# A change to a kernel

A Trainium2 kernel in raw Bass. Each change is traced through the code before it is run; then its result is given, and at the end why.

## The inputs

From the reference program:

~~~python
D_MODEL = 1024
BATCH = 1
SEQ = 256
DEPTH = 1
D_FF = 2816
F_GROUPS = 4
F_GROUP_CH = 128
F_WIDTH = F_GROUPS * F_GROUP_CH
DA_HEADS = 4
DA_HEAD_DIM = 64
DA_V_DIM = 2 * DA_HEAD_DIM
QK_WIDTH = DA_HEADS * 2 * DA_HEAD_DIM
V_WIDTH = DA_HEADS * DA_V_DIM
GATE_WIDTH = 2 * D_MODEL
IN_WIDTH = F_WIDTH + 2 * QK_WIDTH + V_WIDTH + GATE_WIDTH
REL_BUCKETS = 32
REL_MAX_DIST = 128
Q_BLOCK = 128
NORM_EPS = 1e-6
SUBLN_EPS = 1e-5
DEPTH_2 = 2
CHUNK = 64
N_A_LAYERS = DEPTH_2 // 2
N_B_LAYERS = DEPTH_2 - N_A_LAYERS
A_WIDTH = 2 * D_MODEL
A_GROUP_LEN = 128
A_HEAD_CH = 128
A_HEADS = A_WIDTH // A_HEAD_CH
B_HEAD_DIM = 64
B_HEADS = D_MODEL // B_HEAD_DIM
B_WIDTH = B_HEADS * B_HEAD_DIM
B_PREV_CHUNKS = 8
B_BAND = (B_PREV_CHUNKS + 1) * CHUNK
B_LEFT_PAD = B_PREV_CHUNKS * CHUNK
REL_CLIP = 256
N_REL = 2 * REL_CLIP + 1
EPS = 1e-6
NEG_INF = -1e30
_drawn_inputs = setup_inputs
def setup_inputs(seed=0):
    out = dict(first_inputs(seed))
    for name, value in second_inputs(seed + 1).items():
        if name != "x":
            out[name + "_2"] = value
    return out
def setup_inputs(seed=0):
    import zlib
    import numpy as np
    out = dict(_drawn_inputs(seed))
    spreads = {}
    factors = {'ffn1_norm': 4.879,
     'mix_norm': 2.947,
     'lambda_k1': 8.0,
     'lambda_q2': 8.0,
     'subln_g': 7.006,
     'ffn2_norm': 6.946,
     'a_norm_g_2': 3.753,
     'a_ln_g_2': 8.0,
     'a_ln_b_2': 8.0,
     'kv_norm_g_2': 8.0,
     'b_norm_g_2': 8.0,
     'final_norm_g_2': 2.843}
    for name, (base, spread) in spreads.items():
        noise = np.random.default_rng([zlib.crc32(name.encode()), seed]).standard_normal(out[name].shape)
        drawn = base * np.exp(spread * noise) if base else spread * noise
        out[name] = __import__('jax').numpy.asarray(drawn.astype(out[name].dtype))
    for name, factor in factors.items():
        out[name] = (out[name] * factor).astype(out[name].dtype)
    return out
~~~

## The kernel

This version passes the check below. Parts that the changes do not touch are left out, as marked.

~~~python
from contextlib import ExitStack
import numpy as np
import concourse.bass as bass
from concourse import mybir
from concourse.alu_op_type import AluOpType as ALU
P = 128
TOK = 256
NT = TOK // P
D = 1024
KD = D // P
BC = 256
FF = 2816
NF = FF // BC
HEADS1, VDIM1, DH = 4, 128, 64
HEADS2 = 16
AW = 2048
CHUNK = 64
NREL2 = 513
LAMBDA_INIT = 0.2
NEG = -1e30
N_FROM = [1, 2, 3, 4, 5, 6, 7, 8, 12, 16, 23, 32, 46, 64, 91]
BUCKETS = list(range(15, -1, -1)) + list(range(17, 32))
STEPS = [1 - n for n in N_FROM[::-1]] + N_FROM
NSTEP = len(STEPS)
BLOCKS = []
# ... lines 26 to 42 left out
NTH = {b: n for n, b in enumerate(BLOCKS)}
NB = len(BLOCKS)
NRAW, NHL = 4, 4
LEAD = 3
# ... lines 47 to 52 left out
UNITS = [(0, 0), (0, 1), (1, 0), (1, 1), (2, 0), (2, 1), (3, 0), (4, 0), (3, 1), (4, 1),
         (5, 0), (5, 1), (6, 0), (6, 1), (7, 0), (7, 1)]
RS_COL = {("norm", g, t): (32 + 2 * g + t, 1) for g in (0, 1) for t in range(NT)}
# ... lines 56 to 59 left out
RS_ORDER = list(RS_COL)
GAINS = ["ffn1_norm", "mix_norm", "ffn2_norm", "final_norm", "a_norm_g_2", "kv_norm_g_2", "b_norm_g_2",
         "final_norm_g_2"]
def rows_done(g, t, half=1):
    return 2 * UNITS.index((g, t)) + half + 1
def squares_done(g, t):
    return 2 * [u for u in UNITS if u[0] != 6].index((g, t)) + 2
SEMS = {
# ... lines 68 to 76 left out
    "silu": "first gate (bank G) -> SA", "act_b": "second gate (bank U) -> SB", "h": "h in SBUF",
    "hh": "hi part of h", "hl": "lo part of h", "gated_f": "Fourier branch gated", "gated_o": "attention branch gated",
    "bias_pos": "positions, bucket table and steps loaded", "bias_rel": "steps of bias_prepare",
    "bias_dve": "VectorE's additions", "bias_mask": "VectorE's masks",
    "bias_tmp": "GpSimd's products", "bias_acc": "GpSimd's additions",
    "lam": "VectorE's steps of lambda", "lam_act": "exponentials of lambda",
    "m_q": "Q -> SBUF", "m_k": "K -> SBUF", "m_v": "V -> SBUF", "m_uf": "Fourier input -> SBUF",
    "m_s": "score banks", "m_add": "bias added", "m_max": "row maxima", "m_neg": "negated maxima",
# ... lines 85 to 101 left out
def build(nc, T, out):
    f32, f32r, i32, bf16 = mybir.dt.float32, mybir.dt.float32r, mybir.dt.int32, mybir.dt.bfloat16
    ACT, AX = mybir.ActivationFunctionType, mybir.AxisListType
    ctx = ExitStack()
    with ctx:
        KB = 1024
        cursor = [-(-nc.sbuf_base // 64) * 64]
        def at(name, cols, dt, offset):
            return nc.alloc_sbuf_tensor_at(name, [P, cols], dt, offset=offset)
        def region(size):
            cursor[0] += -(-size // 32) * 32
            assert cursor[0] <= nc.sbuf_usable_end
            return cursor[0] - -(-size // 32) * 32
        def sb(name, cols, dt=f32):
            return at(name, cols, dt, region(4 * cols))
        RAW = [sb(f"raw{s}", KD * BC) for s in range(NRAW)]
        HI = [sb(f"hi{s}", KD * BC, f32r) for s in range(NHL)]
        LO = [sb(f"lo{s}", KD * BC, f32r) for s in range(NHL)]
        X = sb("residual", NT * D)
        XN = sb("xn", NT * D)
        xn1 = cursor[0] - 4 * D
        HH_LAST, HL_LAST = at("h_hi_last", 512, f32r, xn1), at("h_lo_last", 512, f32r, xn1 + 2 * KB)
        XT = [sb("xT_hi", KD * TOK, f32r), sb("xT_lo", KD * TOK, f32r)]
        GAIN = [sb("gain0", D), sb("gain1", D)]
        SA, SB, H = sb("stage_a", 512), sb("stage_b", 512), sb("h", 512)
        HH, HL = sb("h_hi", 512, f32r), sb("h_lo", 512, f32r)
        IDENT = sb("ident", P)
        ZERO = at("zero", P, bf16, region(2 * P))
        ST = sb("stats", 112)
        HALF = sb("minus_half", 4)
        r0 = region(16 * KB)
        XK = [at("xTk_hi", KD * TOK, f32r, r0), at("xTk_lo", KD * TOK, f32r, r0 + 8 * KB)]
        FT = [at("fourierT_hi", 4 * TOK, f32r, r0), at("fourierT_lo", 4 * TOK, f32r, r0 + 4 * KB)]
        OT = [at("attnT_hi", 4 * TOK, f32r, r0 + 8 * KB), at("attnT_lo", 4 * TOK, f32r, r0 + 12 * KB)]
        VG = at("v_gelu", NT * AW, f32, r0)
        a0 = region(44 * KB)
        B1 = at("bias1", HEADS1 * NT * TOK, f32, a0)
        QT1, KT1 = at("qT1", 512, f32, a0 + 8 * KB), at("kT1", 512, f32, a0 + 10 * KB)
        V1 = [at("v1a", 512, f32, a0 + 12 * KB), at("v1b", 512, f32, a0 + 14 * KB)]
        UF = at("ufT", 512, f32, a0 + 16 * KB)
        CC = at("dft_ch", 256, f32, a0 + 18 * KB)
        CS = at("dft_tok", NT * 2 * TOK, f32, a0 + 19 * KB)
        PT1 = [at("attnT_a", 512, f32, a0 + 23 * KB), at("attnT_b", 512, f32, a0 + 25 * KB)]
        SUBG = at("subln", VDIM1, f32, a0 + 27 * KB)
        LQ = at("lambda_in", 4 * DH, f32, a0 + 27 * KB + 512)
        REL = at("rel", NT * TOK, f32, a0 + 29 * KB)
        BTMP = at("bias_step", 4 * 512, f32, a0 + 31 * KB)
        STAB = at("step_table", NSTEP * 5, f32, a0 + 39 * KB)
        RBI = at("rel_bias", 32 * HEADS1, f32, a0 + 39 * KB + 704)
        POS = at("positions", 3 * TOK + 8, i32, a0 + 40 * KB + 256)
        APAR = at("ln_slices", 3 * BC, f32, a0)
        WS = at("ws", 2 * P, f32, a0 + 3 * KB)
        WT = at("wsT", 2 * P, f32, a0 + 4 * KB)
        VN = at("v_norm", 512, f32, a0 + 5 * KB)
        VL = at("v_ln", 512, f32, a0 + 7 * KB)
        MX = at("mixed", 512, f32, a0 + 9 * KB)
        HB = at("bias2", HEADS2 * TOK, f32, a0)
        PTB = at("probsT1", 4 * 2 * P, f32, a0 + 16 * KB)
        G, U, M, R = [ctx.enter_context(nc.psum_tensor(n, [P, 512], f32)) for n in ("pG", "pU", "pM", "pR")]
        ACC = [ctx.enter_context(nc.psum_tensor(f"pAcc{i}", [P, 512], f32)) for i in range(4)]
        XBANK, XBANK_M = (G, U, M, R), (G, U, R, ACC[0])
        VSUM = ST[:, 96:112]
        S = {n: ctx.enter_context(nc.semaphore("s_" + n)) for n in SEMS}
        full = [ctx.enter_context(nc.semaphore(f"s_full{s}")) for s in range(NRAW)]
        def v3(ap, a):
            return ap.rearrange("p (a c) -> p a c", a=a)
        def fbc(ap, n):
            return ap.unsqueeze(2).broadcast_to([ap.shape[0], ap.shape[1], n])
        def cols_of(w, j):
            return w.rearrange("(k p) c -> p k c", p=P)[:, :, bass.ts(j, BC)]
        def rows_of(w, j):
            return w.rearrange("(n r p) c -> p n r c", r=2, p=P)[:, j, :, :]
        w_in, a_in, w_kv, w_qz = T["w_in"][0], T["a_w_in_2"][0], T["w_kv_2"], T["b_w_qz_2"][0]
        COLS = {("ffn1", "gate"): (T["ffn1_wg"][0], 0), ("ffn1", "up"): (T["ffn1_wu"][0], 0),
# ... lines 176 to 181 left out
        ROWS = {("ffn1", "down"): T["ffn1_wd"][0], ("gates", "wout"): T["w_out"][0], ("ffn2", "down"): T["ffn2_wd"][0],
# ... lines 183 to 198 left out
        def hi(act, n):
            if n < NB:
                act.wait_ge(full[n % NRAW], LANDED[n])
                if n >= NHL:
                    act.wait_ge(S["used"], n - NHL + 1)
                act.activation(HI[n % NHL][:, :], RAW[n % NRAW][:, :], ACT.Copy).then_inc(S["hi"], 1)
        def lo(dve, n):
            if n < NB:
                dve.wait_ge(S["hi"], n + 1)
                dve.tensor_tensor(LO[n % NHL][:, :], RAW[n % NRAW][:, :], HI[n % NHL][:, :].bitcast(f32),
                                  ALU.subtract).then_inc(S["lo"], 1)
        def load_gain(sp, n):
            w = T[GAINS[n]]
            w = w if len(w.shape) == 1 else w[0]
            if n > 1:
                sp.wait_ge(S["xn"], rows_done(n - 2, 1))
            sp.dma_start(GAIN[n % 2][:, :], w.partition_broadcast(P)).then_inc(S[f"gain{n % 2}"], 16)
# ... lines 216 to 228 left out
        def to_tokens(pe, n, bank, x, tiles=range(NT), half_way=0):
            wh, wl = v3(HI[n % NHL][:, :], KD), v3(LO[n % NHL][:, :], KD)
            for t in tiles:
                o = bank[:, t * BC:(t + 1) * BC]
                for k in range(KD):
                    if half_way and k == KD // 2:
                        pe.wait_ge(S["xt_lo"], half_way)
                    xh, xl = (v3(x[c][:, :], KD)[:, k, t * P:(t + 1) * P] for c in range(2))
                    pe.matmul(o, xh, wh[:, k, :], start=(k == 0), stop=False)
                    pe.matmul(o, xh, wl[:, k, :], start=False, stop=False)
                    end = pe.matmul(o, xl, wh[:, k, :], start=False, stop=(k == KD - 1))
            return end
        CONTRACT = {"ffn1": "down", "gates": "wout", "ffn2": "down", "gmlp": "aout", "chunk": "bout"}
        COUNT = {"ffn1": NF, "gates": 4, "ffn2": NF, "gmlp": 8, "chunk": 4}
        def h_parts(ph, i):
            return (HH_LAST, HL_LAST) if i == COUNT[ph] - 1 else (HH, HL)
        def contract(pe, ph, i, tiles=range(NT)):
# ... lines 246 to 263 left out
        def open_acc(pe):
            for b in ACC:
                pe.matmul(b[:, :], ZERO[:, :], ZERO[:, 0:1].broadcast_to([P, 512]), start=True, stop=False,
                          skip_group_check=True)
        def xt_bank(q, b):
            return (ACC if q == 5 else XBANK_M if q in (1, 4) else XBANK)[b]
        def transposes(pe, q, t):
            g = q if q < 3 else q + 1
            for half in range(2):
                b = 2 * t + half
                pe.wait_ge(S["xn"], rows_done(g, t, half))
                for k in range(4):
                    c = t * D + (4 * half + k) * P
                    end = pe.transpose(xt_bank(q, b)[:, k * P:(k + 1) * P], XN[:, c:c + P], IDENT[:, :])
                end.then_inc(S["xt_ps"], 1)
# ... lines 279 to 311 left out
        def m_dft1(pe, j):
            pe.wait_ge(S["m_uf"], j + 1)
            pe.wait_ge(S["const_in"], 16 * 7)
            pe.wait_ge(S["m_v"], j + 1)
            for t, bank in enumerate((M, R)):
                for g in range(2):
                    end = pe.matmul(bank[:, g * 256:(g + 1) * 256], UF[:, g * TOK + t * P:g * TOK + (t + 1) * P],
                                    CC[:, :], start=True, stop=True)
            end.then_inc(S["m_t1_ps"], 1)
        def m_dft2(pe, j):
            pe.wait_ge(S["m_t1a"], j + 1)
            pe.wait_ge(S["m_t1b"], j + 1)
            for g in range(2):
                for n in range(4):
                    t, c = n // 2, n % 2
                    end = pe.matmul(R[:, g * TOK:(g + 1) * TOK],
                                    (SA, SB)[t][:, g * 256 + c * P:g * 256 + (c + 1) * P],
                                    CS[:, (2 * t + c) * TOK:(2 * t + c + 1) * TOK], start=(n == 0), stop=(n == 3))
            end.then_inc(S["m_ft_ps"], 1)
        def m_pT(pe, j):
            for h in range(2):
                pe.wait_ge(S["m_attn"], 4 * j + 2 * h + 2)
                for qt in range(NT):
                    for kt in range(2):
                        end = pe.transpose(ACC[h][:, kt * TOK + qt * P:kt * TOK + (qt + 1) * P],
                                           XN[:, (2 * h + qt) * 512 + kt * P:(2 * h + qt) * 512 + (kt + 1) * P],
                                           IDENT[:, :])
                end.then_inc(S["m_pT_ps"], 1)
        PVB, OTB = (U, ACC[2]), (ACC[3], ACC[3])
        def m_pv(pe, j):
            pe.wait_ge(S["m_pT"], 2 * j + 2)
            pe.wait_ge(S["m_k"], 2)
            for qt in range(NT):
                for h in range(2):
                    for kt in range(2):
                        end = pe.matmul(PVB[j][:, (2 * qt + h) * P:(2 * qt + h + 1) * P],
                                        PT1[h][:, kt * TOK + qt * P:kt * TOK + (qt + 1) * P],
                                        V1[j][:, kt * BC + h * P:kt * BC + (h + 1) * P], start=(kt == 0), stop=(kt == 1))
            end.then_inc(S["m_pv"], 1)
        def m_oT(pe, j):
            pe.wait_ge(S["m_onn"], 4 * j + 4)
            if j:
                pe.wait_ge(S["m_oT_lo"], j)
            for qt in range(NT):
                for h in range(2):
                    end = pe.transpose(OTB[j][:, h * TOK + qt * P:h * TOK + (qt + 1) * P],
                                       H[:, (2 * qt + h) * P:(2 * qt + h + 1) * P], IDENT[:, :])
            end.then_inc(S["m_oT"], 1)
# ... lines 360 to 497 left out
        def b_pT(pe, i):
            pe.wait_ge(S["b_rcp"], i + 1)
            for bank, heads in ((G, (0, 1)), (U, (2, 3))):
                for c, h in enumerate(heads):
                    for kt in range(2):
                        end = pe.transpose(bank[:, (2 * c + kt) * P:(2 * c + kt + 1) * P],
                                           XN[:, h * TOK + kt * P:h * TOK + (kt + 1) * P], IDENT[:, :])
                end.then_inc(S["b_pT_ps"], 1)
            for h in range(4):
                end = pe.transpose(R[:, h * P:(h + 1) * P], XN[:, D + h * P:D + (h + 1) * P], IDENT[:, :])
            end.then_inc(S["b_pT_ps"], 1)
        def b_pv(pe, i):
            pe.wait_ge(S["b_pTa"], 2 * (i + 1))
            pe.wait_ge(S["b_pTb"], i + 1)
            for h in range(4):
                pe.matmul(R[:, h * DH:(h + 1) * DH], GAIN[0][:, 512 + h * P:512 + (h + 1) * P],
                          XN[:, 1536 + h * DH:1536 + (h + 1) * DH], start=True, stop=True)
                for kt in range(2):
                    end = pe.matmul(R[:, BC + h * DH:BC + (h + 1) * DH], PTB[:, (2 * h + kt) * P:(2 * h + kt + 1) * P],
                                    XN[:, 1536 + kt * BC + h * DH:1536 + kt * BC + (h + 1) * DH],
                                    start=(kt == 0), stop=(kt == 1))
            end.then_inc(S["b_pv"], 1)
        def b_ozT(pe, i):
            pe.wait_ge(S["b_ozz"], i + 1)
            for r in range(2):
                for qt in range(NT):
                    end = pe.transpose(R[:, r * TOK + qt * P:r * TOK + (qt + 1) * P],
                                       H[:, qt * BC + r * P:qt * BC + (r + 1) * P], IDENT[:, :])
            end.then_inc(S["b_ozT"], 1)
# ... lines 527 to 575 left out
        def half_row(t, c):
            return slice(t * D + c * 512, t * D + (c + 1) * 512)
        def square(act, g, t, c):
            act.activation(SA[:, :] if (t, c) == (1, 0) else XN[:, half_row(t, c)], X[:, half_row(t, c)], ACT.Square,
                           scale=D ** -0.5,
                           accum_out=ST[:, 4 * g + 2 * t + c:4 * g + 2 * t + c + 1]).then_inc(S["ssq"], 1)
        def variance(dve, g, t):
            dve.wait_ge(S["ssq"], squares_done(g, t))
            c = RS_COL["norm", g, t][0]
            k = 4 * g + 2 * t
            dve.tensor_scalar(ST[:, c:c + 1], ST[:, k:k + 1], ST[:, k + 1:k + 2], 1e-6, ALU.add,
                              ALU.add).then_inc(S["var"], 1)
        def power(pool, what):
            c, w = RS_COL[what]
            pool.wait_ge(S["var"], RS_ORDER.index(what) + 1)
            pool.tensor_tensor(ST[:, c:c + w], ST[:, c:c + w], HALF[:, 0:w], ALU.pow).then_inc(S["rsqrt"], 1)
        def rows(dve, g, t, dst, rstd_of=None):
            what = ("norm", g if rstd_of is None else rstd_of, t)
            c = RS_COL[what][0]
            dve.wait_ge(S["rsqrt"], RS_ORDER.index(what) + 1)
            dve.wait_ge(S[f"gain{g % 2}"], 16 * (g // 2 + 1))
            for n in range(2):
                dve.scalar_tensor_tensor(out=dst[:, half_row(t, n)], in0=X[:, half_row(t, n)], scalar=ST[:, c:c + 1],
                                         in1=GAIN[g % 2][:, n * 512:(n + 1) * 512], op0=ALU.mult,
                                         op1=ALU.mult).then_inc(S["xn"], 1)
        def add_acc(dve, t, c, scale):
            dve.scalar_tensor_tensor(out=X[:, half_row(t, c)], in0=ACC[2 * t + c][:, :], scalar=scale,
                                     in1=X[:, half_row(t, c)], op0=ALU.mult, op1=ALU.add).then_inc(S["res"], 1)
        def xt_dst(x, b):
            t, half = b // 2, b % 2
            return v3(x[:, :], KD)[:, 4 * half:4 * half + 4, t * P:(t + 1) * P]
        def xt_hi(act, q, x, b):
            act.wait_ge(S["xt_ps"], 4 * q + b + 1)
            act.activation(xt_dst(x[0], b), v3(xt_bank(q, b)[:, :], 4), ACT.Copy).then_inc(S["xt_hi"], 1)
        def xt_lo(dve, q, x, b):
            dve.wait_ge(S["xt_hi"], 4 * q + b + 1)
            dve.tensor_tensor(xt_dst(x[1], b), v3(xt_bank(q, b)[:, :], 4), xt_dst(x[0], b).bitcast(f32),
                              ALU.subtract).then_inc(S["xt_lo"], 1)
        def h_hi(act, ph, i):
            if 0 < i < COUNT[ph] - 1:
                act.wait_ge(S["used"], NTH[ph, CONTRACT[ph], i - 1] + 1)
            act.wait_ge(S["h"], H0[ph] + i + 1)
            act.activation(h_parts(ph, i)[0][:, :], H[:, :], ACT.Copy).then_inc(S["hh"], 1)
        def act_norm(act, r, g, q=None, x=None):
            for t, c in ((0, 0), (0, 1), (1, 0), (1, 1)):
                if q is not None and (t, c) == (1, 0):
                    xt_hi(act, q, x, 0)
                act.wait_ge(S["res"], 4 * r + 2 * t + c + 1)
                square(act, g, t, c)
            if q is not None:
                for b in range(1, 4):
                    xt_hi(act, q, x, b)
        def act_ffn(act, ph):
            for i in range(NF):
                n = NTH[ph, "gate", i]
                act.wait_ge(S["used"], n + 1)
                if H0[ph] + i:
                    act.wait_ge(S["h"], H0[ph] + i)
                act.activation(SA[:, :], G[:, :], ACT.Silu).then_inc(S["silu"], 1)
                hi(act, n + LEAD)
                if i in (0, NF - 1):
                    h_hi(act, ph, i)
                hi(act, n + 1 + LEAD)
                if i:
                    if i < NF - 1:
                        h_hi(act, ph, i)
                    hi(act, n + 2 + LEAD)
            hi(act, NTH[ph, "down", NF - 1] + LEAD)
        def m_softmax_act(act, j):
            for b in range(4):
                act.wait_ge(S["m_neg"], 2 * j + b // 2 + 1)
                for s in range(2):
                    o = XN[:, b * 512 + s * TOK:b * 512 + (s + 1) * TOK]
                    act.activation(o, o, ACT.Exp, bias=ST[:, 80 + 2 * b + s:81 + 2 * b + s],
                                   accum_out=ST[:, 88 + 2 * b + s:89 + 2 * b + s]).then_inc(S["m_exp"], 1)
        def t1_act(act, n):
            act.wait_ge(S["m_t1_ps"], n)
            act.activation(SA[:, :], M[:, :], ACT.Copy).then_inc(S["m_t1a"], 1)
            act.activation(SB[:, :], R[:, :], ACT.Copy).then_inc(S["m_t1b"], 1)
        def m_pT_act(act, j):
            if j:
                act.wait_ge(S["m_pv"], j)
            act.wait_ge(S["m_pT_ps"], 2 * j + 1)
            act.activation(PT1[0][:, :], ACC[0][:, :], ACT.Copy).then_inc(S["m_pT"], 1)
            act.wait_ge(S["m_pT_ps"], 2 * j + 2)
            act.activation(PT1[1][:, :], ACC[1][:, :], ACT.Copy).then_inc(S["m_pT"], 1)
        def ft_act(act, j):
            act.wait_ge(S["m_ft_ps"], j + 1)
            act.activation(FT[0][:, 2 * j * TOK:2 * (j + 1) * TOK], R[:, :], ACT.Copy).then_inc(S["m_ft_hi"], 1)
        def oT_act(act, j):
            act.wait_ge(S["m_oT"], j + 1)
            act.activation(OT[0][:, 2 * j * TOK:2 * (j + 1) * TOK], OTB[j][:, :], ACT.Copy).then_inc(S["m_oT_hi"], 1)
        def m_q_act(act, j):
            act.wait_ge(S["used"], NTH["mixin", "q", j] + 1)
            if j:
                act.wait_ge(S["m_s"], 4 * j)
            act.activation(QT1[:, :], G[:, :], ACT.Copy, scale=DH ** -0.5).then_inc(S["m_q"], 1)
        def m_k_act(act, j):
            act.wait_ge(S["used"], NTH["mixin", "k", j] + 1)
            act.activation(KT1[:, :], U[:, :], ACT.Copy).then_inc(S["m_k"], 1)
        def m_v_act(act, j):
            act.wait_ge(S["used"], NTH["mixin", "v", j] + 1)
            act.activation(V1[j][:, :], M[:, :], ACT.Copy).then_inc(S["m_v"], 1)
        def m_uf_act(act, j):
            act.wait_ge(S["used"], NTH["mixin", "uf", j] + 1)
            if j:
                act.wait_ge(S["m_ssq"], j)
            act.activation(UF[:, :], R[:, :], ACT.Copy).then_inc(S["m_uf"], 1)
        def act_mixin(act):
            act.wait_ge(S["lam"], 4)
# ... lines 686 to 777 left out
        def b_pT_act(act, i):
            act.wait_ge(S["b_pT_ps"], 3 * i + 1)
            act.activation(PTB[:, 0:512], G[:, :], ACT.Copy).then_inc(S["b_pTa"], 1)
            act.wait_ge(S["b_pT_ps"], 3 * i + 2)
            act.activation(PTB[:, 512:1024], U[:, :], ACT.Copy).then_inc(S["b_pTa"], 1)
        def h_hi_chunk(act, i):
            act.wait_ge(S["b_ozT"], i + 1)
            if 0 < i < 3:
                act.wait_ge(S["used"], NTH["chunk", "bout", i - 1] + 1)
            act.activation(h_parts("chunk", i)[0][:, :], R[:, :], ACT.Copy).then_inc(S["hh"], 1)
# ... lines 788 to 826 left out
        def h_lo(dve, ph, i):
            dve.wait_ge(S["hh"], H0[ph] + i + 1)
            a, b = h_parts(ph, i)
            dve.tensor_tensor(b[:, :], H[:, :], a[:, :].bitcast(f32), ALU.subtract).then_inc(S["hl"], 1)
        def dve_residual(dve, r, g, ph, scale, dst):
            for b in range(3):
                dve.wait_ge(S["acc_end"], 3 * r + b + 1)
                add_acc(dve, b // 2, b % 2, scale)
                if b == 1:
                    variance(dve, g, 0)
                    rows(dve, g, 0, dst)
                    if g == 3:
                        variance(dve, 4, 0)
                        rows(dve, 4, 0, XN)
            dve.wait_ge(S["used"], NTH[ph, CONTRACT[ph], COUNT[ph] - 1] + 1)
            add_acc(dve, 1, 1, scale)
        def dve_norm1(dve, q, g, x):
            xt_lo(dve, q, x, 0)
            variance(dve, g, 1)
            xt_lo(dve, q, x, 1)
            rows(dve, g, 1, XN)
            xt_lo(dve, q, x, 2)
            xt_lo(dve, q, x, 3)
        def bias_prepare(dve):
            dve.wait_ge(S["bias_pos"], 64)
            kh, kl = POS[:, TOK:2 * TOK], POS[:, 2 * TOK:3 * TOK]
            q0 = 3 * TOK
            dve.tensor_scalar(kh, POS[:, 0:TOK], 12, None, ALU.arith_shift_right).then_inc(S["bias_rel"], 1)
            dve.tensor_scalar(kl, POS[:, 0:TOK], 4095, None, ALU.bitwise_and).then_inc(S["bias_rel"], 1)
            dve.tensor_scalar(POS[:, q0 + 2:q0 + 4], POS[:, q0:q0 + 2], 12, None,
                              ALU.arith_shift_right).then_inc(S["bias_rel"], 1)
            dve.tensor_scalar(POS[:, q0 + 4:q0 + 6], POS[:, q0:q0 + 2], 4095, None,
                              ALU.bitwise_and).then_inc(S["bias_rel"], 1)
            dve.wait_ge(S["bias_rel"], 4)
            dve.tensor_copy(ST[:, 96:100], POS[:, q0 + 2:q0 + 6]).then_inc(S["bias_rel"], 1)
            dve.wait_ge(S["bias_rel"], 5)
            for t in range(NT):
                dve.tensor_scalar(BTMP[:, t * TOK:(t + 1) * TOK], kh, ST[:, 96 + t:97 + t], 4096.0, ALU.subtract,
                                  ALU.mult).then_inc(S["bias_rel"], 1)
            dve.wait_ge(S["bias_rel"], 7)
            for t in range(NT):
                dve.scalar_tensor_tensor(out=REL[:, t * TOK:(t + 1) * TOK], in0=kl, scalar=ST[:, 98 + t:99 + t],
                                         in1=BTMP[:, t * TOK:(t + 1) * TOK], op0=ALU.subtract,
                                         op1=ALU.add).then_inc(S["bias_rel"], 1)
            rises = STAB[:, 0:4 * NSTEP]
            h4 = HEADS1
            n = len(N_FROM)
            low = RBI[:, 0:(n + 1) * h4]
            dve.tensor_tensor(v3(rises[:, 0:n * h4], n), v3(low[:, 0:n * h4], n)[:, ::-1, :],
                              v3(low[:, h4:], n)[:, ::-1, :], ALU.subtract).then_inc(S["bias_rel"], 1)
            dve.tensor_tensor(rises[:, n * h4:(n + 1) * h4], RBI[:, 17 * h4:18 * h4], RBI[:, 0:h4],
                              ALU.subtract).then_inc(S["bias_rel"], 1)
            dve.tensor_tensor(rises[:, (n + 1) * h4:NSTEP * h4], RBI[:, 18 * h4:32 * h4], RBI[:, 17 * h4:31 * h4],
                              ALU.subtract).then_inc(S["bias_rel"], 1)
        BIAS_REL = 12
        POOL_HEAD = HEADS1 - 1
        POOL_ALSO = [s for s in range(NSTEP) if s % 3 == 2]
        BIAS_DVE = 3 * (NSTEP + 1) - len(POOL_ALSO)
        def bias_rows(h):
            return B1[:, :].rearrange("p (t h k) -> p t h k", t=NT, h=HEADS1)[:, :, h, :]
        def bias_start(dve):
            dve.wait_ge(S["bias_rel"], BIAS_REL)
            for h in range(POOL_HEAD):
                c = BUCKETS[0] * HEADS1 + h
                dve.tensor_scalar(bias_rows(h), v3(REL[:, :], NT), 0.0, RBI[:, c:c + 1], ALU.mult,
                                  ALU.add).then_inc(S["bias_dve"], 1)
        def bias_step(dve, s):
            if s >= NSTEP:
                return
            mask = BTMP[:, 512:1024]
            dve.wait_ge(S["bias_dve"], 3 * (s + 1) - len([k for k in POOL_ALSO if k < s]))
            dve.tensor_scalar(mask, REL[:, :], STAB[:, 4 * NSTEP + s:4 * NSTEP + s + 1], None,
                              ALU.is_ge).then_inc(S["bias_mask"], 1)
            dve.wait_ge(S["bias_mask"], s + 1)
            for h in range(POOL_HEAD - (s in POOL_ALSO)):
                dve.scalar_tensor_tensor(out=bias_rows(h), in0=v3(mask, NT), scalar=STAB[:, 4 * s + h:4 * s + h + 1],
                                         in1=bias_rows(h), op0=ALU.mult, op1=ALU.add).then_inc(S["bias_dve"], 1)
        LAM = 64
        def lambda_dve(dve):
            dve.wait_ge(S["const_in"], 16 * 7)
            for n in range(2):
                a = LQ[:, 2 * n * DH:(2 * n + 1) * DH]
                dve.tensor_tensor(a, a, LQ[:, (2 * n + 1) * DH:(2 * n + 2) * DH], ALU.mult).then_inc(S["lam"], 1)
            dve.wait_ge(S["lam"], 2)
            for n in range(2):
                dve.tensor_reduce(ST[:, LAM + n:LAM + n + 1], LQ[:, 2 * n * DH:(2 * n + 1) * DH], AX.X,
                                  ALU.add).then_inc(S["lam"], 1)
            dve.wait_ge(S["lam_act"], 1)
            dve.tensor_tensor(ST[:, LAM + 4:LAM + 5], ST[:, LAM + 3:LAM + 4], ST[:, LAM + 2:LAM + 3],
                              ALU.subtract).then_inc(S["lam"], 1)
            dve.wait_ge(S["lam"], 5)
            dve.tensor_scalar(ST[:, LAM + 5:LAM + 6], ST[:, LAM + 4:LAM + 5], -LAMBDA_INIT, None,
                              ALU.add).then_inc(S["lam"], 1)
            dve.tensor_scalar(SUBG[:, :], SUBG[:, :], 1.0 - LAMBDA_INIT, None, ALU.mult).then_inc(S["lam"], 1)
        def dve_ffn(dve, ph):
            for i in range(NF):
                n = NTH[ph, "gate", i]
                if ph == "ffn1":
                    if i == 0:
                        bias_prepare(dve)
                    else:
                        bias_step(dve, 3 * (i - 1))
                lo(dve, n + LEAD)
                dve.wait_ge(S["used"], n + 2)
                dve.wait_ge(S["silu"], H0[ph] + i + 1)
                if H0[ph] + i:
                    dve.wait_ge(S["hl"], H0[ph] + i)
                dve.tensor_tensor(H[:, :], U[:, :], SA[:, :], ALU.mult).then_inc(S["h"], 1)
                if i in (0, NF - 1):
                    h_lo(dve, ph, i)
                if ph == "ffn1":
                    if i == 0:
                        bias_start(dve)
                    else:
                        bias_step(dve, 3 * (i - 1) + 1)
                if i < NF - 1:
                    lo(dve, n + 1 + LEAD)
                if i:
                    if i < NF - 1:
                        h_lo(dve, ph, i)
                    if ph == "ffn1":
                        bias_step(dve, 3 * (i - 1) + 2)
                    if i < NF - 1:
                        lo(dve, n + 2 + LEAD)
                    else:
                        lo(dve, n + 1 + LEAD)
        def m_softmax_dve(dve, j):
            if j:
                dve.wait_ge(S["m_pT_ps"], 2 * j)
            dve.wait_ge(S["bias_dve"], BIAS_DVE)
            if j:
                dve.wait_ge(S["bias_acc"], BIAS_ACC)
            for h in range(2):
                sc = v3(XN[:, h * D:(h + 1) * D], 4)
                for st in range(2):
                    dve.wait_ge(S["m_s"], 4 * j + 2 * h + st + 1)
                    dve.tensor_tensor(sc[:, st::2, :], v3(ACC[2 * h + st][:, :], NT), bias_rows(2 * j + h),
                                      ALU.add).then_inc(S["m_add"], 1)
                dve.wait_ge(S["m_add"], 4 * j + 2 * h + 2)
                mx = ST[:, 80 + 4 * h:84 + 4 * h]
                dve.tensor_reduce(mx, sc, AX.X, ALU.max).then_inc(S["m_max"], 1)
                dve.wait_ge(S["m_max"], 2 * j + h + 1)
                dve.tensor_scalar(mx, mx, -1.0, None, ALU.mult).then_inc(S["m_neg"], 1)
        def m_attn_dve(dve, j):
            dve.wait_ge(S["m_exp"], 8 * j + 8)
# ... lines 972 to 977 left out
            for b in range(4):
                e1, e2 = XN[:, b * 512:b * 512 + TOK], XN[:, b * 512 + TOK:(b + 1) * 512]
                dve.wait_ge(S["m_c2"], 4 * j + b + 1)
                dve.tensor_scalar(e2, e2, ST[:, 89 + 2 * b:90 + 2 * b], None, ALU.mult).then_inc(S["m_t2"], 1)
                dve.wait_ge(S["m_t2"], 4 * j + b + 1)
                dve.scalar_tensor_tensor(out=e1, in0=e1, scalar=ST[:, 88 + 2 * b:89 + 2 * b], in1=e2, op0=ALU.mult,
                                         op1=ALU.add).then_inc(S["m_attn"], 1)
        def ft_dve(dve, j):
            sl = slice(2 * j * TOK, 2 * (j + 1) * TOK)
            dve.wait_ge(S["m_ft_hi"], j + 1)
            dve.tensor_tensor(FT[1][:, sl], R[:, :], FT[0][:, sl].bitcast(f32), ALU.subtract).then_inc(S["m_ft_lo"], 1)
        def onorm_dve(dve, j):
# ... lines 990 to 997 left out
            r = ST[:, 74:78]
            dve.tensor_reduce(r, v3(UF[:, :], 4), AX.X, ALU.add).then_inc(S["m_ssq"], 1)
            dve.wait_ge(S["m_ssq"], j + 1)
            dve.tensor_scalar(r, r, 1.0 / VDIM1, 1e-5, ALU.mult, ALU.add).then_inc(S["var"], 1)
            dve.wait_ge(S["rsqrt"], RS_ORDER.index(("head", j)) + 1)
            for c in range(4):
                o = H[:, c * P:(c + 1) * P]
                dve.scalar_tensor_tensor(out=o, in0=o, scalar=ST[:, 74 + c:75 + c], in1=SUBG[:, :], op0=ALU.mult,
                                         op1=ALU.mult).then_inc(S["m_onn"], 1)
        def oT_dve(dve, j):
            sl = slice(2 * j * TOK, 2 * (j + 1) * TOK)
            dve.wait_ge(S["m_oT_hi"], j + 1)
            dve.tensor_tensor(OT[1][:, sl], OTB[j][:, :], OT[0][:, sl].bitcast(f32),
                              ALU.subtract).then_inc(S["m_oT_lo"], 1)
# ... lines 1012 to 1126 left out
        def b_after_v(dve, i):
# ... lines 1128 to 1139 left out
            dve.tensor_tensor(v3(XN[:, D:1536], 4)[:, :, ::-1], v3(R[:, :], 4)[:, :, ::-1], hb[:, :, 0:P],
                              ALU.add).then_inc(S["b_add"], 1)
            dve.wait_ge(S["b_add"], 3 * i + 3)
            dve.tensor_reduce(ST[:, 84:88], v3(XN[:, D:1536], 4), AX.X, ALU.max).then_inc(S["b_max"], 1)
            dve.wait_ge(S["b_max"], 2 * i + 2)
            dve.tensor_scalar(ST[:, 84:88], ST[:, 84:88], -1.0, None, ALU.mult).then_inc(S["b_neg"], 1)
        def b_oz_dve(dve, i):
            dve.wait_ge(S["b_pv"], i + 1)
            for t in range(NT):
                inv = ST[:, 92 - 4 * t:96 - 4 * t]
                dve.tensor_tensor(v3(H[:, t * BC:(t + 1) * BC], 4), v3(R[:, t * BC:(t + 1) * BC], 4), fbc(inv, DH),
                                  ALU.mult).then_inc(S["b_oz"], 1)
            dve.wait_ge(S["b_oz"], 2 * (i + 1))
            dve.wait_ge(S["b_sz"], i + 1)
            dve.tensor_tensor(H[:, :], H[:, :], SA[:, :], ALU.mult).then_inc(S["b_ozz"], 1)
        def b_hl_dve(dve, i):
            dve.wait_ge(S["hh"], H0["chunk"] + i + 1)
            a, b = h_parts("chunk", i)
            dve.tensor_tensor(b[:, :], R[:, :], a[:, :].bitcast(f32), ALU.subtract).then_inc(S["hl"], 1)
        def b_pT_dve(dve, i):
            dve.wait_ge(S["b_pT_ps"], 3 * i + 3)
            dve.tensor_copy(GAIN[0][:, 512:1024], R[:, :]).then_inc(S["b_pTb"], 1)
# ... lines 1162 to 1194 left out
                        b_oz_dve(dve, 3)
                        b_hl_dve(dve, 3)
                    lo(dve, n + 4 + LEAD)
        BIAS_ACC = 1 + NSTEP + 1 + len(POOL_ALSO) + 1
        def pool_step(pool, k, s, head, acc):
            tmp = BTMP[:, 0:512]
            pool.wait_ge(S["bias_acc"], 1 + k + (k >= NSTEP))
            pool.tensor_scalar(tmp, REL[:, :], STAB[:, 4 * NSTEP + s:4 * NSTEP + s + 1],
                               STAB[:, 4 * s + head:4 * s + head + 1], ALU.is_ge, ALU.mult).then_inc(S["bias_tmp"], 1)
            pool.wait_ge(S["bias_tmp"], k + 1)
            pool.tensor_tensor(acc, acc, v3(tmp, NT), ALU.add).then_inc(S["bias_acc"], 1)
        def pool_bias(pool):
            pool.wait_ge(S["bias_rel"], BIAS_REL)
            c = BUCKETS[0] * HEADS1 + POOL_HEAD
            pool.tensor_scalar(bias_rows(POOL_HEAD), v3(REL[:, :], NT), 0.0, RBI[:, c:c + 1], ALU.mult,
                               ALU.add).then_inc(S["bias_acc"], 1)
            for s in range(NSTEP):
                pool_step(pool, s, s, POOL_HEAD, bias_rows(POOL_HEAD))
            part2 = v3(BTMP[:, 1024:1536], NT)
            pool.memset(BTMP[:, 1024:1536], 0.0).then_inc(S["bias_acc"], 1)
            for n, s in enumerate(POOL_ALSO):
                if n == len(POOL_ALSO) // 2:
                    power(pool, ("norm", 1, 0))
                    power(pool, ("norm", 1, 1))
                pool_step(pool, NSTEP + n, s, POOL_HEAD - 1, part2)
            pool.wait_ge(S["bias_dve"], BIAS_DVE)
            pool.wait_ge(S["bias_acc"], BIAS_ACC - 1)
            pool.tensor_tensor(bias_rows(POOL_HEAD - 1), bias_rows(POOL_HEAD - 1), part2,
                               ALU.add).then_inc(S["bias_acc"], 1)
        def load_ln_params(pool, i):
            pool.dma_start(APAR[:, :], T["a_par"][i, :].partition_broadcast(P)).then_inc(S["a_par"], 16)
        def load_w_s(pool, i):
            ws = T["a_w_s_2"][0].rearrange("(n h) t s -> t n h s", h=2)
            pool.dma_start(v3(WS[:, :], 2), ws[:, i, :, :]).then_inc(S["a_ws"], 16)
# ... lines 1229 to 1262 left out
        def _(pool):
# ... lines 1264 to 1270 left out
            power(pool, ("norm", 0, 0))
            power(pool, ("norm", 0, 1))
            pool_bias(pool)
            for what in RS_ORDER[4:RS_ORDER.index(("norm", 4, 1)) + 1]:
                power(pool, what)
            pool.wait_ge(S["res"], 12)
            load_ln_params(pool, 0)
            load_w_s(pool, 0)
            power(pool, ("ln",))
            for i in range(8):
# ... lines 1281 to 1285 left out
                pool.wait_ge(S["a_vg"], i + 1)
                pool.tensor_tensor(v3(VL[:, :], NT), v3(VL[:, :], NT), b, ALU.add).then_inc(S["a_vs"], 1)
                if i < 7:
                    pool.wait_ge(S["a_wt_ps"], i + 1)
# ... lines 1290 to 1355 left out
        def _(pe):
            pe.wait_ge(S["ident"], 2)
            pe.wait_ge(S["zeros"], 1)
            pe_ffn(pe, "ffn1", 0)
            pe_mixin(pe)
            pe_gates(pe)
            pe_ffn(pe, "ffn2", 2)
            pe_gmlp(pe)
            pe_chunk(pe)
def kernel(**inputs):
    import concourse.bacc as bacc
    from concourse.bass_utils import run_bass_kernel_spmd
    arrays = {name: np.ascontiguousarray(a) for name, a in inputs.items()}
# ... lines 1369 to 1371 left out
    arrays["dft_ch"] = (np.concatenate([np.cos(ang_c), np.sin(ang_c)], 1) / np.sqrt(P * TOK)).astype(np.float32)
    dft = np.stack([np.cos(ang_t), -np.sin(ang_t)]).reshape(2, NT, P, TOK)
    arrays["dft_tok"] = np.ascontiguousarray(dft.transpose(2, 1, 0, 3)).astype(np.float32)
    arrays["steps"] = np.array(STEPS, np.float32)
    parts = [arrays.pop(name).reshape(AW // BC, BC) for name in ("a_ln_g_2", "a_ln_b_2", "a_b_s_2")]
    arrays["a_par"] = np.concatenate(parts, axis=1)
    nc = bacc.Bacc("TRN2", target_bir_lowering=False, num_devices=1)
    T = {name: nc.dram_tensor("in_" + name, a.shape, mybir.dt.from_np(a.dtype), kind="ExternalInput").ap()
         for name, a in arrays.items()}
    out = nc.dram_tensor("out", (1, TOK, D), mybir.dt.float32, kind="ExternalOutput").ap()
# ... lines 1382 to 1385 left out
~~~

## The check

Each version is built for the chip and then run in the instruction-level simulator with its race detector on. The run must end, and the outputs must be finite and agree with the reference within bounds. A version can fail by a data race, a semaphore race, a deadlock, NaN or inf, wrong values, a read of memory that it has not written, or a refusal by the build. The simulator fills memory that was never written with NaN and refuses most reads of bytes that still belong to an earlier tile.

## Change 1, to the kernel above

~~~diff
--- before.py
+++ after.py
@@ -77,8 +77,8 @@
     "silu": "first gate (bank G) -> SA", "act_b": "second gate (bank U) -> SB", "h": "h in SBUF",
     "hh": "hi part of h", "hl": "lo part of h", "gated_f": "Fourier branch gated", "gated_o": "attention branch gated",
     "bias_pos": "positions, bucket table and steps loaded", "bias_rel": "steps of bias_prepare",
-    "bias_dve": "VectorE's additions", "bias_mask": "VectorE's masks",
-    "bias_tmp": "GpSimd's products", "bias_acc": "GpSimd's additions",
+    "bias_sign": "ScalarE's signs of key - query - step", "bias_prod": "its products of them with the rises",
+    "bias_dve": "VectorE's sums (2 heads a step)", "bias_acc": "GpSimd's additions (2 heads at once)",
     "lam": "VectorE's steps of lambda", "lam_act": "exponentials of lambda",
     "m_q": "Q -> SBUF", "m_k": "K -> SBUF", "m_v": "V -> SBUF", "m_uf": "Fourier input -> SBUF",
     "m_s": "score banks", "m_add": "bias added", "m_max": "row maxima", "m_neg": "negated maxima",
@@ -145,7 +145,10 @@
         SUBG = at("subln", VDIM1, f32, a0 + 27 * KB)
         LQ = at("lambda_in", 4 * DH, f32, a0 + 27 * KB + 512)
         REL = at("rel", NT * TOK, f32, a0 + 29 * KB)
-        BTMP = at("bias_step", 4 * 512, f32, a0 + 31 * KB)
+        BTMP = at("bias_step", 2 * 1024, f32, a0 + 31 * KB)
+        PROD = [BTMP[:, b * 1024:(b + 1) * 1024] for b in range(2)]
+        SGN = [at(f"bias_sign{b}", 512, f32, r0 + b * 2 * KB) for b in range(4)]
+        BASE = at("bias_base", HEADS1, f32, a0 + 43 * KB + 512)
         STAB = at("step_table", NSTEP * 5, f32, a0 + 39 * KB)
         RBI = at("rel_bias", 32 * HEADS1, f32, a0 + 39 * KB + 704)
         POS = at("positions", 3 * TOK + 8, i32, a0 + 40 * KB + 256)
@@ -628,18 +631,25 @@
         def act_ffn(act, ph):
             for i in range(NF):
                 n = NTH[ph, "gate", i]
+                bias = ph == "ffn1" and i > 0
                 act.wait_ge(S["used"], n + 1)
                 if H0[ph] + i:
                     act.wait_ge(S["h"], H0[ph] + i)
                 act.activation(SA[:, :], G[:, :], ACT.Silu).then_inc(S["silu"], 1)
                 hi(act, n + LEAD)
+                if bias:
+                    bias_sign(act, 3 * (i - 1))
                 if i in (0, NF - 1):
                     h_hi(act, ph, i)
                 hi(act, n + 1 + LEAD)
+                if bias:
+                    bias_sign(act, 3 * (i - 1) + 1)
                 if i:
                     if i < NF - 1:
                         h_hi(act, ph, i)
                     hi(act, n + 2 + LEAD)
+                    if bias:
+                        bias_sign(act, 3 * (i - 1) + 2)
             hi(act, NTH[ph, "down", NF - 1] + LEAD)
         def m_softmax_act(act, j):
             for b in range(4):
@@ -878,29 +888,49 @@
                               ALU.subtract).then_inc(S["bias_rel"], 1)
             dve.tensor_tensor(rises[:, (n + 1) * h4:NSTEP * h4], RBI[:, 18 * h4:32 * h4], RBI[:, 17 * h4:31 * h4],
                               ALU.subtract).then_inc(S["bias_rel"], 1)
-        BIAS_REL = 12
-        POOL_HEAD = HEADS1 - 1
-        POOL_ALSO = [s for s in range(NSTEP) if s % 3 == 2]
-        BIAS_DVE = 3 * (NSTEP + 1) - len(POOL_ALSO)
-        def bias_rows(h):
-            return B1[:, :].rearrange("p (t h k) -> p t h k", t=NT, h=HEADS1)[:, :, h, :]
-        def bias_start(dve):
-            dve.wait_ge(S["bias_rel"], BIAS_REL)
-            for h in range(POOL_HEAD):
-                c = BUCKETS[0] * HEADS1 + h
-                dve.tensor_scalar(bias_rows(h), v3(REL[:, :], NT), 0.0, RBI[:, c:c + 1], ALU.mult,
-                                  ALU.add).then_inc(S["bias_dve"], 1)
-        def bias_step(dve, s):
+            first, final = BUCKETS[0] * h4, BUCKETS[-1] * h4
+            dve.tensor_tensor(BASE[:, :], RBI[:, first:first + h4], RBI[:, final:final + h4],
+                              ALU.add).then_inc(S["bias_rel"], 1)
+            dve.wait_ge(S["bias_rel"], 13)
+            dve.tensor_scalar(rises, rises, 0.5, None, ALU.mult).then_inc(S["bias_rel"], 1)
+            dve.tensor_scalar(BASE[:, :], BASE[:, :], 0.5, None, ALU.mult).then_inc(S["bias_rel"], 1)
+        BIAS_REL = 15
+        BIAS_DVE, BIAS_ACC = 2 * NSTEP, NSTEP - 1
+        B1_OF = B1[:, :].rearrange("p (t h k) -> p t h k", t=NT, h=HEADS1)
+        def bias_sign(act, s):
             if s >= NSTEP:
                 return
-            mask = BTMP[:, 512:1024]
-            dve.wait_ge(S["bias_dve"], 3 * (s + 1) - len([k for k in POOL_ALSO if k < s]))
-            dve.tensor_scalar(mask, REL[:, :], STAB[:, 4 * NSTEP + s:4 * NSTEP + s + 1], None,
-                              ALU.is_ge).then_inc(S["bias_mask"], 1)
-            dve.wait_ge(S["bias_mask"], s + 1)
-            for h in range(POOL_HEAD - (s in POOL_ALSO)):
-                dve.scalar_tensor_tensor(out=bias_rows(h), in0=v3(mask, NT), scalar=STAB[:, 4 * s + h:4 * s + h + 1],
-                                         in1=bias_rows(h), op0=ALU.mult, op1=ALU.add).then_inc(S["bias_dve"], 1)
+            act.wait_ge(S["bias_rel"], BIAS_REL)
+            if s >= 4:
+                act.wait_ge(S["bias_dve"], 2 * (s - 3))
+            act.activation(SGN[s % 4][:, :], REL[:, :], ACT.Sign,
+                           bias=STAB[:, 4 * NSTEP + s:4 * NSTEP + s + 1]).then_inc(S["bias_sign"], 1)
+            act.wait_ge(S["bias_sign"], s + 1)
+            if s >= 3:
+                act.wait_ge(S["bias_acc"], s - 2)
+            for h in (2, 3):
+                rise = STAB[:, 4 * s + h:4 * s + h + 1]
+                if s == 0:
+                    act.activation(B1_OF[:, :, h, :], v3(SGN[0][:, :], NT), ACT.Identity, bias=BASE[:, h:h + 1],
+                                   scale=rise).then_inc(S["bias_prod"], 1)
+                else:
+                    act.activation(PROD[s % 2].rearrange("p (t h k) -> p t h k", t=NT, h=2)[:, :, h - 2, :],
+                                   v3(SGN[s % 4][:, :], NT), ACT.Copy, scale=rise).then_inc(S["bias_prod"], 1)
+        def bias_sum(dve, s):
+            if s >= NSTEP:
+                return
+            dve.wait_ge(S["bias_sign"], s + 1)
+            if s:
+                dve.wait_ge(S["bias_dve"], 2 * s)
+            for h in range(2):
+                rise = STAB[:, 4 * s + h:4 * s + h + 1]
+                if s == 0:
+                    dve.tensor_scalar(B1_OF[:, :, h, :], v3(SGN[0][:, :], NT), rise, BASE[:, h:h + 1], ALU.mult,
+                                      ALU.add).then_inc(S["bias_dve"], 1)
+                else:
+                    dve.scalar_tensor_tensor(out=B1_OF[:, :, h, :], in0=v3(SGN[s % 4][:, :], NT), scalar=rise,
+                                             in1=B1_OF[:, :, h, :], op0=ALU.mult,
+                                             op1=ALU.add).then_inc(S["bias_dve"], 1)
         LAM = 64
         def lambda_dve(dve):
             dve.wait_ge(S["const_in"], 16 * 7)
@@ -925,7 +955,7 @@
                     if i == 0:
                         bias_prepare(dve)
                     else:
-                        bias_step(dve, 3 * (i - 1))
+                        bias_sum(dve, 3 * (i - 1))
                 lo(dve, n + LEAD)
                 dve.wait_ge(S["used"], n + 2)
                 dve.wait_ge(S["silu"], H0[ph] + i + 1)
@@ -934,18 +964,15 @@
                 dve.tensor_tensor(H[:, :], U[:, :], SA[:, :], ALU.mult).then_inc(S["h"], 1)
                 if i in (0, NF - 1):
                     h_lo(dve, ph, i)
-                if ph == "ffn1":
-                    if i == 0:
-                        bias_start(dve)
-                    else:
-                        bias_step(dve, 3 * (i - 1) + 1)
+                if ph == "ffn1" and i:
+                    bias_sum(dve, 3 * (i - 1) + 1)
                 if i < NF - 1:
                     lo(dve, n + 1 + LEAD)
                 if i:
                     if i < NF - 1:
                         h_lo(dve, ph, i)
                     if ph == "ffn1":
-                        bias_step(dve, 3 * (i - 1) + 2)
+                        bias_sum(dve, 3 * (i - 1) + 2)
                     if i < NF - 1:
                         lo(dve, n + 2 + LEAD)
                     else:
@@ -960,7 +987,7 @@
                 sc = v3(XN[:, h * D:(h + 1) * D], 4)
                 for st in range(2):
                     dve.wait_ge(S["m_s"], 4 * j + 2 * h + st + 1)
-                    dve.tensor_tensor(sc[:, st::2, :], v3(ACC[2 * h + st][:, :], NT), bias_rows(2 * j + h),
+                    dve.tensor_tensor(sc[:, st::2, :], v3(ACC[2 * h + st][:, :], NT), B1_OF[:, :, 2 * j + h, :],
                                       ALU.add).then_inc(S["m_add"], 1)
                 dve.wait_ge(S["m_add"], 4 * j + 2 * h + 2)
                 mx = ST[:, 80 + 4 * h:84 + 4 * h]
@@ -1195,32 +1222,14 @@
                         b_oz_dve(dve, 3)
                         b_hl_dve(dve, 3)
                     lo(dve, n + 4 + LEAD)
-        BIAS_ACC = 1 + NSTEP + 1 + len(POOL_ALSO) + 1
-        def pool_step(pool, k, s, head, acc):
-            tmp = BTMP[:, 0:512]
-            pool.wait_ge(S["bias_acc"], 1 + k + (k >= NSTEP))
-            pool.tensor_scalar(tmp, REL[:, :], STAB[:, 4 * NSTEP + s:4 * NSTEP + s + 1],
-                               STAB[:, 4 * s + head:4 * s + head + 1], ALU.is_ge, ALU.mult).then_inc(S["bias_tmp"], 1)
-            pool.wait_ge(S["bias_tmp"], k + 1)
-            pool.tensor_tensor(acc, acc, v3(tmp, NT), ALU.add).then_inc(S["bias_acc"], 1)
         def pool_bias(pool):
-            pool.wait_ge(S["bias_rel"], BIAS_REL)
-            c = BUCKETS[0] * HEADS1 + POOL_HEAD
-            pool.tensor_scalar(bias_rows(POOL_HEAD), v3(REL[:, :], NT), 0.0, RBI[:, c:c + 1], ALU.mult,
-                               ALU.add).then_inc(S["bias_acc"], 1)
-            for s in range(NSTEP):
-                pool_step(pool, s, s, POOL_HEAD, bias_rows(POOL_HEAD))
-            part2 = v3(BTMP[:, 1024:1536], NT)
-            pool.memset(BTMP[:, 1024:1536], 0.0).then_inc(S["bias_acc"], 1)
-            for n, s in enumerate(POOL_ALSO):
-                if n == len(POOL_ALSO) // 2:
-                    power(pool, ("norm", 1, 0))
-                    power(pool, ("norm", 1, 1))
-                pool_step(pool, NSTEP + n, s, POOL_HEAD - 1, part2)
-            pool.wait_ge(S["bias_dve"], BIAS_DVE)
-            pool.wait_ge(S["bias_acc"], BIAS_ACC - 1)
-            pool.tensor_tensor(bias_rows(POOL_HEAD - 1), bias_rows(POOL_HEAD - 1), part2,
-                               ALU.add).then_inc(S["bias_acc"], 1)
+            for s in range(1, NSTEP):
+                pool.wait_ge(S["bias_prod"], 2 * (s + 1))
+                if s > 1:
+                    pool.wait_ge(S["bias_acc"], s - 1)
+                pool.tensor_tensor(B1_OF[:, :, 2:4, :], B1_OF[:, :, 2:4, :],
+                                   PROD[s % 2].rearrange("p (t h k) -> p t h k", t=NT, h=2),
+                                   ALU.add).then_inc(S["bias_acc"], 1)
         def load_ln_params(pool, i):
             pool.dma_start(APAR[:, :], T["a_par"][i, :].partition_broadcast(P)).then_inc(S["a_par"], 16)
         def load_w_s(pool, i):
@@ -1271,7 +1280,7 @@
             power(pool, ("norm", 0, 0))
             power(pool, ("norm", 0, 1))
             pool_bias(pool)
-            for what in RS_ORDER[4:RS_ORDER.index(("norm", 4, 1)) + 1]:
+            for what in RS_ORDER[2:RS_ORDER.index(("norm", 4, 1)) + 1]:
                 power(pool, what)
             pool.wait_ge(S["res"], 12)
             load_ln_params(pool, 0)
@@ -1372,7 +1381,7 @@
     arrays["dft_ch"] = (np.concatenate([np.cos(ang_c), np.sin(ang_c)], 1) / np.sqrt(P * TOK)).astype(np.float32)
     dft = np.stack([np.cos(ang_t), -np.sin(ang_t)]).reshape(2, NT, P, TOK)
     arrays["dft_tok"] = np.ascontiguousarray(dft.transpose(2, 1, 0, 3)).astype(np.float32)
-    arrays["steps"] = np.array(STEPS, np.float32)
+    arrays["steps"] = 0.5 - np.array(STEPS, np.float32)
     parts = [arrays.pop(name).reshape(AW // BC, BC) for name in ("a_ln_g_2", "a_ln_b_2", "a_b_s_2")]
     arrays["a_par"] = np.concatenate(parts, axis=1)
     nc = bacc.Bacc("TRN2", target_bir_lowering=False, num_devices=1)
~~~

### Trace

**Step 1, the hunks in order.**
- SEMS: `bias_mask` and `bias_tmp` go, `bias_sign` and `bias_prod` come. The count is unchanged.
- Memory: BTMP is declared as 2 x 1024 columns. PROD[0..1] are its halves. SGN[0..3] sit at r0 to r0+8 KB. BASE is 4 columns at a0+43 KB+512.
- `act_ffn`: three `bias_sign` calls per trip i>0 of ffn1.
- `bias_prepare`: BASE is added and the rises halved. BIAS_REL is 15.
- `bias_sum` replaces `bias_start` and `bias_step` on VectorE, for heads 0 and 1. ScalarE makes products for heads 2 and 3.
- `dve_ffn`: calls are renamed and `bias_start` is dropped.
- `m_softmax_dve`: `bias_rows` becomes a `B1_OF` slice.
- `pool_bias`: only additions remain. The `power` calls for norm 1 move after it (slice from 2).
- Host: `steps` becomes 0.5 - STEPS.

**Step 2, bytes.** NSTEP is 15+15 = 30. STAB takes 30*5*4 = 600 bytes from 39 KB, below RBI at 39 KB+704. RBI takes 512 and ends at 39 KB+1216, below POS at 39 KB+1280. POS has 776 columns, 3104 bytes, ending at 43 KB+288. BASE occupies 43 KB+512 to +528, inside the 44 KB region. BTMP is still 8 KB, from 31 to 39 KB. No region grows.

**Step 3, the sum.** BUCKETS has 16+15 = 31 entries and there are 30 rises. The old form is b15 plus each rise times [rel >= step]. With [..] = (1+sign)/2 it becomes (b15+b31)/2 plus the sum of rise/2 times sign, since the rises telescope to b31-b15. Rise 0 is RBI 14 minus 15, rise 14 is 0 minus 1, rise 15 is 17 minus 0, and rise 29 is 31 minus 30. BASE takes `first` = 15*4 and `final` = 31*4, then is halved. The sign argument is rel + 0.5 - step, never zero for integers: rel = step gives +0.5, rel = step-1 gives -0.5. REL is exact for small differences. The values agree up to rounding.

**Step 4, `bias_rel`.** Increments: 4 shifts and masks, 5, 7, 9, three rise tensors make 12, BASE makes 13. `dve.wait_ge(S["bias_rel"], 13)` stands before the in-place scalings, so they read finished data. The two scalings give 15, and ScalarE waits for 15. The step and bucket tables were loaded under `bias_pos` 64, which VectorE awaited, so ScalarE's reads of STAB, REL and BASE follow. VectorE's own read of BASE and the rises in `bias_sum(0)` has no `bias_rel` wait. Is it stale? It waits `bias_sign` 1, whose increment comes from an ACTIVATE issued after the wait for 15, so the order is closed through ScalarE.

**Step 5, SGN slots.** s=0 writes SGN[0]. The next write is s=4, behind `bias_dve` >= 2, both sums of s=0. ScalarE's own product reads of SGN[0]: at s=3 it waited `bias_acc` >= 1, which GpSimd reaches only after `bias_prod` >= 4, covering the products of s=0 and 1. For s=17: `bias_dve` >= 28 covers sum 13, and the earlier `bias_acc` >= 14 covers product 13. For s=29: `bias_dve` 52 covers sum 25. ScalarE's product reads after its sign write are fenced by `bias_sign` >= s+1.

**Step 6, PROD slots.** s=1 writes PROD[1], s=2 PROD[0], neither read yet by GpSimd. BTMP's first half was used in `bias_prepare`, finished before 15. s=3 rewrites PROD[1] after `bias_acc` >= 1, that is step 1 added. s=29 waits 27, and step 27 used PROD[1]. GpSimd at s waits `bias_prod` 2(s+1): 4 at s=1, which includes the two Identity writes of s=0 into B1 heads 2 and 3. From s=2 it waits its own `bias_acc` s-1, which is enough here.

**Step 7, B1.** VectorE adds heads 0 and 1 after `bias_dve` 2s, so same-engine read-after-write is fenced. Final counts: `bias_dve` 60 = 2*NSTEP and `bias_acc` 29 = NSTEP-1. Softmax j=0 reads heads 0 and 1 after 60, j=1 reads heads 2 and 3 after 29. Each head has exactly one such waiter in the printed text.

**Step 8, could the three engines lock?** Trips i=1..10 give s=0..29, so all are issued. In trip i, VectorE first waits sign 3(i-1), issued by ScalarE after Silu i and `hi(n+3)`. Silu needs `used` n+1 and h of trip i-1. PE needs `lo(n)`, and the previous trip issued lo up to n+2 (its n is 3 lower, plus 2 plus LEAD). `hi(n+3)` needs `used` n. The second sign follows `hi(n+4)`, needing `used` n+1. The third follows `hi(n+5)`, needing `used` n+2, for which `lo(n+1)` is ready.
`h_hi(i)` in a middle trip needs `used` of down i-1, block n+2, with `lo(n+2)` already issued and hl of i-1 too. VectorE issues H before sum 3(i-1)+1, so `h` does not depend on a later sign. The loader's text is left out; RAW slot n+5 reuses that of n+1, whose lo is old.

**Step 9, last trip.** At i=10 ScalarE issues sign 27, then `h_hi(10)`, which waits h 11. VectorE needs only sign 27 before H. After that `h_lo(10)` waits hh, given. Sum 28 waits sign 28, sum 29 waits sign 29 after `hi(n+5)`, whose `used` n+2 (up) has already been met. Does `bias_acc` hold it? Sign 29 waits 27, and GpSimd has only the two norm 0 powers before it, needed to start ffn1 at all. No cycle.

**Step 10, powers.** Norm 1 sits at RS_ORDER indices 2 and 3. They formerly ran inside the bias loop and are now picked up by the slice from 2, once each and in the same order. `pool_bias` depends only on ffn1 work, so norm 1 cannot be a precondition of it.

**Step 11, the r0 overlay.** XK, FT, OT and VG share r0. Who writes them first? `ft_act` writes FT[0] (r0 to 4 KB). ScalarE before it passed `act_norm`'s `res` waits, incremented by VectorE after sum 29 in its in-order queue, so sums 28 and 29 are read out. FT[1] by VectorE follows `m_ft_hi`, hence ScalarE's last product reads. No printed ffn1 code touches r0. The act_mixin lines are partly left out.

**Step 12, operands.** Sign takes a [P,1] bias, Identity takes both pointers, Copy takes a [P,1] scale; the Trainium skill's ScalarE page gives scale and bias as immediates or per-partition pointers. Does Copy differ? The table page only says id 128/129 have special handling, without a ban; a residue stays. VectorE's two pointer scalars are both fp32. GpSimd's operands are three free dimensions at most, all in SBUF. All start at partition 0.

**Step 13, weighing.** No fault is established. The riskiest access is ScalarE's rewrite of SGN[s % 4], closed by `act.wait_ge(S["bias_dve"], 2 * (s - 3))` together with the earlier `bias_acc` wait. The remaining doubts are Copy with a pointer scale and unseen uses of removed names. The forecast is a pass.

Verdict before the run: it passes the check (chance of passing: 88 in 100).

### Result

The version passed the check. It also gave the right result on a Trainium2 chip.

## Why change 1 passed

A near version deadlocked:

~~~text
DeadlockException: Deadlock detected!
simulate(): machine quiescent with 40 timeline(s) still parked — deadlock:
  core 0 I-1028: parked on SemWait { wait: SyncWait { sync_type: semaphore, id: 117, ant_name: Some("s_xt_ps"), wait_mode: sem_ge_imm, wait_value: Some(5), wait_reg: None }, receive_overhead_ns: 8 }
  core 0 I-202: parked on SemWait { wait: SyncWait { sync_type: semaphore, id: 101, ant_name: Some("s_lo"), wait_mode: sem_ge_imm, wait_value: Some(35), wait_reg: None }, receive_overhead_ns: 0 }
[cut]
~~~

From that version to this one:

~~~diff
--- before.py
+++ after.py
@@ -1281,5 +1281,5 @@
             power(pool, ("norm", 0, 1))
             pool_bias(pool)
-            for what in RS_ORDER[4:RS_ORDER.index(("norm", 4, 1)) + 1]:
+            for what in RS_ORDER[2:RS_ORDER.index(("norm", 4, 1)) + 1]:
                 power(pool, what)
             pool.wait_ge(S["res"], 12)
~~~

The easiest place to break is the handover of the norm 1 powers. The old `pool_bias` issued `power(pool, ("norm", 1, 0))` and `power(pool, ("norm", 1, 1))` inside its second loop. The rewrite deletes that loop, so both calls vanish. In `RS_ORDER` they stand at indices 2 and 3, and the changed line `for what in RS_ORDER[2:RS_ORDER.index(("norm", 4, 1)) + 1]:` issues them exactly once, in order, after the bias additions.

The near version kept the slice from 4. GpSimd's next `power`, at index 4, then waits `var` >= 5, while VectorE's `rows` for norm 1, tile 0 waits `rsqrt` >= 3 with only 2 given. No `xn` rows of norm 1 follow, so PE cannot transpose them. I-1028 is parked on `s_xt_ps` >= 5, which is `xt_hi` with q=1, b=0 (4*1+0+1), the first transposed bank of norm 1. I-202 waits for `s_lo` >= 35, the lo part of block 34, which the stalled VectorE has not issued: its last `lo` in ffn1 is `lo(dve, n + 1 + LEAD)` with n = 29, block 33. The message does not name the waiting engine. The value fits a loader that reuses the RAW slot of block 34 for block 38, but the loader's text is left out. The cycle is read from the code's waits; the printed part of the message does not show the `rsqrt` or `var` waiters.

The new buffers are held by `act.wait_ge(S["bias_dve"], 2 * (s - 3))` for VectorE's reads of SGN and by `act.wait_ge(S["bias_acc"], s - 2)` for PROD.

The trace in hindsight. The forecast was right. Step 10 decided it: both powers are picked up by the slice from 2, and `pool_bias` does not depend on them. It did not follow what would happen without them.

Step 9 is false in "Sign 29 waits 27": the Sign waits `bias_dve` 52, and `bias_acc` >= 27 comes after it, before the products; step 28's earlier wait was 26. Step 11 is false in "No printed ffn1 code touches r0": `bias_sign` writes SGN there.

Steps 8 and 9 rest on the left-out block order and loader, step 11 on partly left-out `act_mixin`. The pass settles that no deadlock arises in the simulator. The build and the correct chip result settle step 12's doubt about Copy with a pointer scale, and show that no omitted use of a removed name breaks the build.

To carry over. When a rewritten helper loses calls that also advance a shared ordered semaphore, list them and check that each is issued once elsewhere in the same order; here the start index of the following `RS_ORDER` slice had to move with them.
